# A change to a kernel

A Trainium2 kernel in raw Bass. Each change is traced through the code before it is run; then its result is given, and at the end why.

## The inputs

From the reference program:

~~~python
D_MODEL = 2048
BATCH = 1
SEQ = 256
DEPTH = 1
MEM_LEN = 256
EPS = 1e-6
POOL_WINDOWS = (2, 4, 8, 16)
POOL_GROUP_DIM = D_MODEL // 8
POOL_DIM = POOL_GROUP_DIM * len(POOL_WINDOWS)
HGRN_DK = 128
HGRN_DV = 128
HGRN_HEADS = D_MODEL // 256
HGRN_DIM = HGRN_HEADS * HGRN_DK
MIX_DIM = POOL_DIM + HGRN_DIM
IN_DIM = POOL_DIM + 4 * HGRN_DIM
CHUNK = 64
XATTN_HEADS = 4
XATTN_HEAD_DIM = D_MODEL // XATTN_HEADS
N_GROUPS = 4
EXPERTS_PER_GROUP = 4
N_EXPERTS = N_GROUPS * EXPERTS_PER_GROUP
TOP_K_INNER = 2
D_EXPERT = D_MODEL // 4
DEPTH_2 = 2
GRID_W = 64
D_MIX = D_MODEL
N_MIXERS = 4
D_GROUP = D_MIX // N_MIXERS
HEAD_DIM = 64
N_NA_HEADS = D_GROUP // HEAD_DIM
N_RET_HEADS = D_GROUP // HEAD_DIM
N_FFT_GROUPS = 4
FFT_GROUP_DIM = D_GROUP // N_FFT_GROUPS
NA_KH_MAX = 8
NA_KW = 16
RET_CHUNK = 128
CONV_WIDTH = 31
ROPE_BASE = 10000.0
N_IN_PIECES = 13
D_IN = N_IN_PIECES * D_GROUP
_drawn_inputs = setup_inputs
def setup_inputs(seed=0):
    out = dict(first_inputs(seed))
    for name, value in second_inputs(seed + 1).items():
        if name != "x":
            out[name + "_2"] = value
    return out
def setup_inputs(seed=0):
    import zlib
    import numpy as np
    out = dict(_drawn_inputs(seed))
    spreads = {}
    factors = {'norm_mix': 2.734,
     'pool_scale': 3.293,
     'hgrn_norm': 3.107,
     'norm_xattn': 4.638,
     'norm_mem': 8.0,
     'norm_ffn': 3.586,
     'norm_g_2': 8.0,
     'b_ada_2': 6.231,
     'na_rel_bias_2': 8.0,
     'conv_b_2': 8.0,
     'conv_ln_g_2': 8.0,
     'conv_ln_b_2': 8.0,
     'final_g_2': 5.522}
    for name, (base, spread) in spreads.items():
        noise = np.random.default_rng([zlib.crc32(name.encode()), seed]).standard_normal(out[name].shape)
        drawn = base * np.exp(spread * noise) if base else spread * noise
        out[name] = __import__('jax').numpy.asarray(drawn.astype(out[name].dtype))
    for name, factor in factors.items():
        out[name] = (out[name] * factor).astype(out[name].dtype)
    return out
~~~

## The kernel

This version passes the check below. Parts that the changes do not touch are left out, as marked.

~~~python
from contextlib import ExitStack
import numpy as np
import concourse.bass as bass
from concourse import mybir
F32 = mybir.dt.float32
F16 = mybir.dt.float16
ALU = mybir.AluOpType
ACT = mybir.ActivationFunctionType
AX = mybir.AxisListType
P = 128
T = 256
TT = T // P
D = 2048
KC = D // P
EPS = 1e-6
W_SCALE = 256.0
BLK = 2048
RAW = 4
# ... lines 19 to 21 left out
HEADS = 8
SUB = 32
# ... lines 24 to 30 left out
LAYERS = 2
# ... lines 32 to 34 left out
GRID_W, NA_KW, NA_KH = 64, 16, 8
REL_H, REL_W = 2 * NA_KH - 1, 2 * NA_KW - 1
TAPS = 31
DH = 64
NEG = -1.0e30
def constants():
# ... lines 41 to 45 left out
    norm = 1.0 / np.sqrt(T * P)
    for name, m in (("dft_cos", np.cos(ang) * norm), ("dft_nsin", -np.sin(ang) * norm)):
        out[name] = m.reshape(TT, P, T).transpose(1, 0, 2).reshape(P, TT * T)
    half = DH // 2
# ... lines 50 to 101 left out
def build(nc, A, table, const_at, window_counts, out, dbg=()):
    ctx = ExitStack()
    with ctx:
# ... lines 105 to 107 left out
        def S(name):
            if name not in sems:
                sems[name] = ctx.enter_context(nc.semaphore(name))
            return sems[name]
# ... lines 112 to 121 left out
        XT = sb("XT", [P, KC, T])
        H = sb("H", [P, 2 * BLK])
        xh = H[:, 0:BLK].bitcast(F16).rearrange("p (c t) -> p c t", t=T)
        xl = H[:, BLK:2 * BLK].bitcast(F16).rearrange("p (c t) -> p c t", t=T)
        H0 = H[:, 0:BLK]
        Z = sb("Z", [P, 52, T])
        Y = sb("Y", [P, KC, T])
        W = sb("W", [P, 4 * BLK])
# ... lines 130 to 134 left out
        ones = sb("ones", [P, P])
# ... lines 136 to 140 left out
        MOD = sb("MOD", [P, LAYERS, 3 * KC])
        GAIN = sb("GAIN", [P, KC])
# ... lines 143 to 150 left out
        MB = ctx.enter_context(nc.psum_tensor("MB", [P, 4, 512], F32))
# ... lines 152 to 159 left out
        def col(name, i=0, n=1):
            return PC[:, row_at[name] + i:row_at[name] + i + n]
# ... lines 162 to 165 left out
        Zn = Z[:, 32:48, :]
        SUMS = Z[:, 0:48, :].rearrange("p c t -> p (c t)")
        ADA = W[:, :].rearrange("p (a b n) -> p a b n", b=2, n=BLK)[:, :, 1, :]
        INV = 1.0 / W_SCALE
        def taken(eng, ph, j, i=0):
            b = at[ph][0] + j
            eng.wait_ge(raw_taken[b % RAW], b // RAW + 1 + i)
        def done(eng, ph, j, i=0):
# ... lines 174 to 198 left out
        def _(sp):
# ... lines 200 to 204 left out
            def load(ph, j, src, shape, i=0):
# ... lines 206 to 208 left out
                dst = raw[:, b % RAW, 0:n].rearrange("p (c n) -> p c n", n=shape[-1])
                sp.dma_start(dst, src).then_inc(raw_full[b % RAW], 16)
# ... lines 211 to 226 left out
            def load_moe(j, i, src):
                b = at["moe"][0] + j
                sp.wait_ge(raw_taken[b % RAW], b // RAW + 3 * i)
                dst = raw[:, b % RAW, :].rearrange("p (a c n) -> p a c n", a=1, n=src.shape[-1])
                sp.dma_start(dst, src).then_inc(raw_full[b % RAW], 16)
# ... lines 232 to 254 left out
        def _(gp):
            gp.memset(ones[:, :], 1.0).then_inc(S("fills"), 1)
# ... lines 257 to 282 left out
            src, trailing, fills = u, [], [3]
            def link(ins):
                ins.then_inc(S("fills"), 1)
                fills[0] += 1
            for k in range(4):
                dst = Z[:, 32 + 8 * (k % 2):40 + 8 * (k % 2), :]
                d = 1 << k
                link(gp.tensor_copy(dst[:, 2 * k:, 0:d], src[:, 2 * k:, 0:d]))
                link(gp.tensor_tensor(dst[:, 2 * k:, d:], src[:, 2 * k:, d:], src[:, 2 * k:, 0:T - d], ALU.add))
                gp.wait_ge(S("fills"), fills[0])
                trailing.append(dst[:, 2 * k:2 * k + 2, :])
                src = dst
            count = Z[:, 48:52, :]
            for g in range(4):
                link(gp.tensor_tensor(trailing[g], trailing[g], count[:, g:g + 1, :].broadcast_to([P, 2, T]), ALU.mult))
                gp.wait_ge(S("fills"), fills[0])
                gp.tensor_tensor(Y[:, 2 * g:2 * g + 2, :], trailing[g], u[:, 2 * g:2 * g + 2, :], ALU.subtract).then_inc(S("pooled"), 1)
# ... lines 300 to 310 left out
            bias = W[:, 0:2 * BLK].rearrange("p (q h k) -> p q h k", q=TT, k=T)
            mask = const("na_mask")
            for l in range(LAYERS):
                gp.wait_ge(S("norm_out4"), 4) if l == 0 else gp.wait_ge(S("na_sc"), HEADS * l)
                rb = A["na_rel_bias_2"]
                for h in range(HEADS):
                    for r in range(T // GRID_W):
                        src = bass.AP(rb.tensor, ((l * HEADS + h) * REL_H + NA_KH - 1 - r) * REL_W + NA_KW - GRID_W,
                                      [[1, GRID_W], [REL_W, T // GRID_W], [1, GRID_W]])
                        q = r * GRID_W % P
                        dst = bias[q:q + GRID_W, r * GRID_W // P, h].rearrange("p (a k) -> p a k", k=GRID_W)
                        gp.dma_start(dst, src).then_inc(S("bias_in"), 16)
                gp.wait_ge(S("bias_in"), 16 * HEADS * (T // GRID_W) * (l + 1))
                gp.wait_ge(S("consts"), 16)
                for q in range(TT):
                    gp.tensor_tensor(bias[:, q], bias[:, q], mask[:, None, :].broadcast_to([P, HEADS, T]), ALU.add).then_inc(S("bias_masked"), 1)
        @block.scalar
        def _(act):
            def split(ph, j, i=0):
# ... lines 330 to 332 left out
                act.activation(w_hi[:, s % SPL, :], raw[:, b % RAW, :], ACT.Copy, scale=W_SCALE).then_inc(hi_done, 1)
            def linear(ph, z=None, then=None, steps=()):
                def evict(u, i):
                    done(act, ph, 2 * u + 1, i)
                    act.activation(Z[:, bass.ds(i * 4 + z + 2 * u, 2), :], GB[:, u, :].rearrange("p (c t) -> p c t", t=T),
                                   ACT.Copy, scale=INV).then_inc(bank_free[u], 1)
# ... lines 339 to 355 left out
            def square(n, src, squares=Zn):
                c = 12 if n in EARLY_SUMS else 0
                read_out(act, before.get(n, "w_in"))
                act.activation(squares[:, c:, :], src[:, c:, :], ACT.Square).then_inc(S("norm_sq"), 1)
            def square_early(ph):
                def step():
                    for b in range(2):
                        act.wait_ge(bank_free[b], uses[ph][b] + 3)
                    act.activation(Zn[:, 0:12, :], XT[:, 0:12, :], ACT.Square).then_inc(S("early_sq"), 1)
                return [(4, step)]
            def root(n):
                act.wait_ge(S("norm_var"), n + 1)
                act.activation(nstd, ssum, ACT.Sqrt).then_inc(S("norm_std"), 1)
            def norm_sq(n, src, squares=Zn, ph=None):
                if ph is not None:
                    split(ph, 0)
                square(n, src, squares)
                if ph is not None:
                    split(ph, 1)
                root(n)
            def norm_parts(k, shift=None):
                for g in range(4):
                    act.wait_ge(S("norm_h"), 4 * k + g + 1)
                    if shift is not None:
                        for c in range(4 * g, 4 * g + 4):
                            ins = act.activation(xh[:, c, :], Zn[:, c, :], ACT.Identity, bias=shift(c))
                        ins.then_inc(S("norm_hi"), 1)
                        continue
                    act.activation(xh[:, 4 * g:4 * g + 4, :], Zn[:, 4 * g:4 * g + 4, :], ACT.Copy).then_inc(S("norm_hi"), 1)
            for g in range(8):
                act.wait_ge(S("x_tr"), g + 1)
                act.activation(XT[:, g % 4 * 4:g % 4 * 4 + 4, g // 4 * P:g // 4 * P + P],
                               MB[:, g % 4, :].rearrange("p (c t) -> p c t", t=P), ACT.Copy).then_inc(S("x_t"), 1)
            act.wait_ge(S("x_t"), 8)
            before = {2: "wk", 3: "moe", 4: "z0", 6: "z1", 7: "end"}
            norm_sq(0, XT[:, :, :], ph="w_in")
            for g in range(ROW_TILES):
                act.wait_ge(S("rows_t"), g + 1)
                act.activation(PCt[:, g, :], MB[:, 1 + g % 3, 0:P], ACT.Copy).then_inc(S("cols"), 1)
            act.wait_ge(S("cols"), ROW_TILES)
            act.activation(SM[:, 24:40], col("c_2", 0, 16), ACT.Silu).then_inc(S("c_silu"), 1)
            norm_parts(0)
            F = Z[:, 16:24, :].rearrange("p h t -> p (h t)")
            EO = Z[:, 48:52, :].rearrange("p h t -> p (h t)")
            Y1 = Y[:, 8:16, :].rearrange("p h t -> p (h t)")
            pieces = [n for start, end in IN_ORDER for n in range(start, end)]
            def evict_in(k, u):
                done(act, "w_in", 4 * k + 2 * u + 1)
                c = 4 * pieces[k] + 2 * u
                act.activation(Z[:, c:c + 2, :], GB[:, u, :].rearrange("p (c t) -> p c t", t=T), ACT.Copy, scale=INV).then_inc(bank_free[u], 1)
# ... lines 406 to 445 left out
            for g in range(4):
                act.wait_ge(S("v_tr"), g + 1)
                act.activation(Z[:, 40 + 2 * g:42 + 2 * g, :].rearrange("p c t -> p (c t)"), MB[:, g, :], ACT.Copy).then_inc(S("v_rows"), 1)
            act.activation(Z[:, 32:40, :], Z[:, 32:40, :], ACT.Silu).then_inc(S("g_silu"), 1)
            act.wait_ge(S("pool_mm"), 1)
            for c in range(8):
                act.activation(Y[:, c, :], GB[:, c // 2, c % 2 * T:c % 2 * T + T], ACT.Copy, scale=col("pool_scale", c)).then_inc(S("pool_out"), 1)
            act.wait_ge(S("state_k"), 1)
            for g in range(4):
                act.wait_ge(S("kt_tr"), g + 1)
                act.activation(w0[:, g * 512:g * 512 + 512], MB[:, 2 + g % 2, :], ACT.Copy).then_inc(S("kt_rows"), 1)
            Fh = Z[:, 16:24, :]
            ahead_of("w_out")
            for a in range(TT):
                act.wait_ge(S("o_done"), a + 1)
                act.activation(Fh[:, :, a * P:a * P + P], MB[:, 0:2, :].rearrange("p b (h t) -> p (b h) t", t=P), ACT.Copy).then_inc(S("o_copied"), 1)
# ... lines 462 to 464 left out
            act.activation(xh[:, 0:8, :], Y[:, 0:8, :], ACT.Copy).then_inc(S("mix_hi"), 1)
            act.wait_ge(S("o_ms"), 1)
            act.activation(Z[:, 24:32, :].rearrange("p h t -> p (h t)"), MB[:, :, :].rearrange("p b n -> p (b n)"), ACT.Ln,
                           bias=eps[:, :], scale=1.0 / P).then_inc(S("o_std"), 1)
            act.wait_ge(S("o_std"), 1)
            act.activation(w0, Z[:, 24:32, :].rearrange("p h t -> p (h t)"), ACT.Exp, scale=-0.5).then_inc(S("o_std"), 1)
            for g in (2, 3):
                act.wait_ge(S("hgrn_y"), g - 1)
                act.activation(xh[:, 4 * g:4 * g + 4, :], Y[:, 4 * g:4 * g + 4, :], ACT.Copy).then_inc(S("mix_hi"), 1)
            def mem_columns():
                for g in range(8):
                    act.wait_ge(S("x_tr"), 8 + g + 1)
                    act.activation(Y[:, g % 4 * 4:g % 4 * 4 + 4, g // 4 * P:g // 4 * P + P],
                                   MB[:, g % 4, :].rearrange("p (c t) -> p c t", t=P), ACT.Copy).then_inc(S("x_t"), 1)
            def mem_square():
                act.wait_ge(S("x_t"), 16)
                square(1, Y[:, :, :])
# ... lines 482 to 484 left out
            norm_parts(1)
            split("wk", 1)
            linear("wk", 0, then="wv", steps=[(1, lambda: square(2, XT[:, :, :]))])
            split("wv", 1)
            linear("wv", 16, then="wq", steps=[(2, lambda: root(2))])
            norm_parts(2)
# ... lines 491 to 494 left out
            for g in range(8):
                act.wait_ge(S("xv_tr"), g + 1)
                act.activation(W[:, g * 512:g * 512 + 512], MB[:, 2 + g % 2, :], ACT.Copy).then_inc(S("xv_rows"), 1)
            split("wo", 1)
            for h in range(X_HEADS):
                act.wait_ge(S("x_max"), h + 1)
                for a in range(TT):
                    act.activation(p[:, h, a, :], MB[:, h % 2, a * T:a * T + T], ACT.Exp, bias=NAS[:, 4 * h + a:4 * h + a + 1],
                                   scale=X_DH ** -0.5, accum_out=NAS[:, 4 * h + 2 + a:4 * h + 3 + a]).then_inc(S("x_exp"), 1)
            def x_hi(h):
                act.wait_ge(S("x_y"), 2 * h + 2)
                act.activation(xh[:, 4 * h:4 * h + 4, :], Y[:, 4 * h:4 * h + 4, :], ACT.Copy).then_inc(S("mix_hi"), 1)
            for h in range(X_HEADS):
                act.wait_ge(S("x_ptr"), h + 1)
                act.activation(pT[:, h], MB[:, 2, :].rearrange("p (a k) -> p a k", k=T), ACT.Copy).then_inc(S("x_pt"), 1)
                if h:
                    x_hi(h - 1)
                for b in range(2):
                    act.wait_ge(S("x_o"), 2 * h + b + 1)
                    act.activation(Y[:, 4 * h + 2 * b:4 * h + 2 * b + 2, :], MB[:, b, :].rearrange("p (a k) -> p a k", k=T), ACT.Copy).then_inc(S("x_y"), 1)
            x_hi(3)
            linear("wo", steps=square_early("wo"))
            norm_sq(3, XT[:, :, :], ph="moe")
            norm_parts(3)
            for a in range(TT):
                act.wait_ge(S("r_mm"), 1)
                act.activation(RT[:, 20 * a:20 * a + 20], MB[:, 1, 20 * a:20 * a + 20], ACT.Copy).then_inc(S("r_logits"), 1)
# ... lines 522 to 525 left out
            def spread_weights():
                act.wait_ge(S("r_tr"), 1)
                act.activation(RT[0:16, 136:392], MB[0:16, 1, 0:T], ACT.Copy).then_inc(S("r_t"), 1)
                comb = Y
                for g in range(8):
                    act.wait_ge(S("r_bc"), g + 1)
                    act.activation(comb[:, 2 * g:2 * g + 2, :], MB[:, 2 + g % 2, :].rearrange("p (a k) -> p a k", k=T), ACT.Copy).then_inc(S("comb"), 1)
# ... lines 533 to 538 left out
            def hid_hi(e, u):
                act.wait_ge(S("hid"), e * 2 + u + 1)
                act.activation(hh[:, 2 * u:2 * u + 2, :], hid[:, u], ACT.Copy).then_inc(S("hid_hi"), 1)
# ... lines 542 to 561 left out
                        hid_hi(e, 0)
                    if j == 11:
                        silu(e, 1, 8 + 9, i)
            for j in range(4):
                split("moe", 8 + j, 3 * (N_EXP - 1))
                if j == 1:
                    hid_hi(N_EXP - 1, 1)
            norm_sq(4, XT[:, :, :], Y[:, :, :], ph="z0")
# ... lines 570 to 576 stand in the diff
                norm_parts(4 + l, shift=lambda c: MOD[:, l, c:c + 1])
                ph = f"z{l}"
                def evict(chunk, u, i, j=0):
                    done(act, ph, 2 * u + 1 + j, i)
                    act.activation(Z[:, bass.ds(chunk, 2), :], GB[:, u, :].rearrange("p (c t) -> p c t", t=T),
                                   ACT.Copy, scale=INV).then_inc(bank_free[u], 1)
                def piece(n, i, j, last):
                    if last is not None:
                        split(ph, j, i)
                        split(ph, j + 1, i)
                        evict(last, 1, i, j - 4)
                    split(ph, j + 2, i)
# ... lines 589 to 604 left out
                act.activation(ssum, GB[:, 2, 0:T], ACT.Copy, scale=1.0 / 512).then_inc(S("conv_mean"), 1)
# ... lines 606 to 609 left out
                for k, dst in enumerate((nv, rv)):
                    for a in range(TT):
                        act.wait_ge(S("zv_tr"), 4 * l + 2 * k + a + 1)
                        act.activation(dst[:, a, :], MB[:, 2 * k + a, :], ACT.Copy).then_inc(S("zv_rows"), 1)
# ... lines 614 to 616 left out
                for b in range(4):
                    act.wait_ge(S("fft_ch"), 4 * l + b + 1)
                    act.activation(fa[:, b, :], MB[:, b, :], ACT.Copy).then_inc(S("fft_a"), 1)
                act.wait_ge(S("conv_var"), l + 1)
                act.activation(nstd, GB[:, 3, 0:T], ACT.Sqrt, bias=eps[:, :], scale=1.0 / 512).then_inc(S("conv_std"), 1)
                fy = Z[:, 0:4, :]
                for b in range(2):
                    act.wait_ge(S("fft_tok"), 2 * l + b + 1)
                    act.activation(fy[:, 2 * b:2 * b + 2, :], MB[:, b, :].rearrange("p (a k) -> p a k", k=T), ACT.Copy).then_inc(S("fft_y"), 1)
                act.wait_ge(S("conv_n"), 4 * l + 4)
                act.activation(ca, ca, ACT.Silu).then_inc(S("conv_s"), 1)
                def na_exp(h):
                    pr = w2[:, h % 2 * 512:h % 2 * 512 + 512].rearrange("p (a k) -> p a k", k=T)
                    act.wait_ge(S("na_max"), 8 * l + h + 1)
                    for a in range(TT):
                        act.activation(pr[:, a, :], MB[:, h % 2, a * T:a * T + T], ACT.Exp, scale=DH ** -0.5, bias=NAS[:, 4 * (h % 2) + a:4 * (h % 2) + a + 1],
                                       accum_out=NAS[:, 4 * (h % 2) + 2 + a:4 * (h % 2) + 3 + a]).then_inc(S("na_exp"), 1)
                ahead_of(f"mix{l}")
                def mixed_hi(g, n):
                    act.wait_ge(S("mixed"), 4 * l + n)
                    act.activation(xh[:, 4 * g:4 * g + 4, :], Y[:, 4 * g:4 * g + 4, :], ACT.Copy).then_inc(S("mix_hi"), 1)
                na_exp(0)
                for h in range(HEADS):
# ... lines 640 to 646 left out
                    act.activation(pt, MB[:, 2, :], ACT.Copy).then_inc(S("na_pt"), 1)
# ... lines 648 to 656 left out
                act.activation(Z[:, 8:12, :], ms, ACT.Ln, bias=eps[:, :], scale=1.0 / DH).then_inc(S("ret_std"), 1)
# ... lines 658 to 661 left out
            norm_sq(7, XT[:, :, :])
            for g in range(8):
                act.wait_ge(S("out_tr"), g + 1)
                act.activation(W[:, g * 512:g * 512 + 512], MB[:, g % 4, :], ACT.Copy).then_inc(S("out_rows"), 1)
        @block.vector
        def _(dve):
            steps = [0]
            def link(ins, wait=True):
                steps[0] += 1
                ins.then_inc(S("dve_step"), 1)
                if wait:
                    dve.wait_ge(S("dve_step"), steps[0])
            def split(ph, j, i=0):
                b, s = at[ph][0] + j, at[ph][1] + j
                dve.wait_ge(hi_done, s + 1 + 4 * i)
                dve.scalar_tensor_tensor(w_lo[:, s % SPL, :], raw[:, b % RAW, :], W_SCALE, w_hi[:, s % SPL, :],
                                         ALU.mult, ALU.subtract).then_inc(raw_taken[b % RAW], 1)
            def linear(ph, add=False, gate=None, steps=()):
                def evict(u, i):
                    done(dve, ph, 2 * u + 1, i)
                    if gate is None:
                        x = XT[:, bass.ds(i * 4 + 2 * u, 2), :]
# ... lines 684 to 686 left out
                    for k in range(2):
                        x = XT[:, bass.ds(i * 4 + 2 * u + k, 1), :]
# ... lines 689 to 713 left out
            def sum_early(n):
                def step():
                    dve.wait_ge(S("early_sq"), EARLY_SUMS.index(n) + 1)
                    dve.tensor_reduce(rstd, Zn[:, 0:12, :].rearrange("p c t -> p t c"), AX.X, ALU.add).then_inc(S("early_sum"), 1)
                return [(4, step)]
            def sums(n, squares=Zn):
                dve.wait_ge(S("norm_sq"), n + 1)
                c = 12 if n in EARLY_SUMS else 0
                dve.tensor_reduce(ssum, squares[:, c:, :].rearrange("p c t -> p t c"), AX.X, ALU.add).then_inc(S("norm_sum"), 1)
            def means(n):
                dve.wait_ge(S("norm_ms"), n + 1)
                dve.tensor_scalar(ssum, MB[:, 0, 0:T], 1.0 / D, EPS, ALU.mult, ALU.add).then_inc(S("norm_var"), 1)
            def norm_root(n):
                dve.wait_ge(S("norm_std"), n + 1)
                inverse_root(rstd, nstd, ssum)
                if n == 0:
                    dve.wait_ge(S("cols"), ROW_TILES)
            def apply(n, g, src, gain, dst=Zn, ready="norm_h"):
                for c in range(4 * g, 4 * g + 4):
                    ins = dve.scalar_tensor_tensor(dst[:, c, :], src[:, c, :], gain(c), rstd, ALU.mult, ALU.mult)
                ins.then_inc(S(ready), 1)
            def norm_lo(k, g, shift=None):
                dve.wait_ge(S("norm_hi"), 4 * k + g + 1)
                if shift is not None:
                    for c in range(4 * g, 4 * g + 4):
                        ins = dve.scalar_tensor_tensor(xl[:, c, :], Zn[:, c, :], shift(c), xh[:, c, :], ALU.add, ALU.subtract)
                    ins.then_inc(S("norm_lo"), 1)
                    return
                dve.tensor_tensor(xl[:, 4 * g:4 * g + 4, :], Zn[:, 4 * g:4 * g + 4, :], xh[:, 4 * g:4 * g + 4, :],
                                  ALU.subtract).then_inc(S("norm_lo"), 1)
            def finish_norm(n, src, gain, parts, shift=None, ph=None):
                norm_root(n)
                for half in (0, 2):
                    apply(n, half, src, gain)
                    apply(n, half + 1, src, gain)
                    norm_lo(parts, half, shift)
                    norm_lo(parts, half + 1, shift)
                    if ph is not None and half == 0:
                        split(ph, 1)
            def norm(n, src, gain, parts, shift=None, ph=None):
                if ph is not None:
                    split(ph, 0)
                sums(n)
                means(n)
                finish_norm(n, src, gain, parts, shift, ph)
            def norm_out(n, gain, dst=Zn, squares=Zn, ph=None):
                if ph is not None:
                    split(ph, 0)
                sums(n, squares)
                means(n)
                norm_root(n)
                for g in range(4):
                    apply(n, g, XT, gain, dst, ready=f"norm_out{n}")
                    if ph is not None and g == 1:
                        split(ph, 1)
            norm(0, XT, lambda c: col("norm_mix", c), parts=0, ph="w_in")
            dve.wait_ge(S("cols"), ROW_TILES)
            dve.tensor_tensor(SM[:, 0:8], col("hgrn_lb_logits", 0, 8), col("hgrn_lb_logits", 8, 8), ALU.subtract).then_inc(S("lb_diff"), 1)
            Fh = Z[:, 16:24, :]
            F = Fh.rearrange("p h t -> p (h t)")
            Q = Z[:, 8:16, :].rearrange("p h t -> p (h t)")
            EO = Z[:, 48:52, :].rearrange("p h t -> p (h t)").rearrange("p (g s) -> p g s", s=HALF)
            Y1 = Y[:, 8:16, :].rearrange("p h t -> p (h t)")
# ... lines 777 to 788 left out
            def running(k):
                if k == 0:
                    dve.wait_ge(S("log_f"), 1)
                src, dst = (by_chunk(w) for w in ((F, w1), (w1, F))[k % 2])
                d = 1 << k
                link(dve.tensor_copy(dst[:, :, 0:d], src[:, :, 0:d]), wait=False)
                link(dve.tensor_tensor(dst[:, :, d:], src[:, :, d:], src[:, :, 0:SUB - d], ALU.add))
            def exponents(k):
                if k == 0:
                    dve.tensor_tensor(F.rearrange("p (g s) -> p g s", s=HALF), ah, ah[:, :, HALF // 2 - 1:HALF // 2].broadcast_to([P, 2 * NG, HALF]),
                                      ALU.subtract).then_inc(S("exponents"), 1)
                elif k == 1:
                    dve.wait_ge(S("pooled"), 4)
                    dve.tensor_tensor(EO, a[:, :, HALF + HALF // 2 - 1:HALF + HALF // 2].broadcast_to([P, NG, HALF]), a[:, :, 0:HALF],
                                      ALU.subtract).then_inc(S("exponents"), 1)
                else:
                    dve.tensor_tensor(by_chunk(Y1), a[:, :, SUB - 1:SUB].broadcast_to([P, NG, SUB]), a, ALU.subtract).then_inc(S("exponents"), 1)
# ... lines 806 to 817 left out
            def decay_log():
# ... lines 819 to 822 left out
                link(dve.scalar_tensor_tensor(LG[:, 0:32], LG[:, 0:32], 0.0, um, ALU.min, ALU.subtract))
# ... lines 824 to 883 left out
            dve.tensor_tensor(xl[:, 0:8, :], Y[:, 0:8, :], xh[:, 0:8, :], ALU.subtract).then_inc(S("mix_lo"), 1)
# ... lines 885 to 889 left out
            for g in (2, 3):
                dve.tensor_tensor(Y[:, 4 * g:4 * g + 4, :], Y[:, 4 * g:4 * g + 4, :], chunks(w0)[:, 4 * g - 8:4 * g - 4, :], ALU.mult).then_inc(S("hgrn_y"), 1)
            for g in (2, 3):
                dve.wait_ge(S("mix_hi"), g)
                dve.tensor_tensor(xl[:, 4 * g:4 * g + 4, :], Y[:, 4 * g:4 * g + 4, :], xh[:, 4 * g:4 * g + 4, :], ALU.subtract).then_inc(S("mix_lo"), 1)
# ... lines 895 to 930 left out
            for h in range(X_HEADS):
                dve.wait_ge(S("mix_hi"), 3 + h + 1)
                dve.tensor_tensor(xl[:, 4 * h:4 * h + 4, :], Y[:, 4 * h:4 * h + 4, :], xh[:, 4 * h:4 * h + 4, :], ALU.subtract).then_inc(S("mix_lo"), 1)
# ... lines 934 to 942 left out
            mx, shift, ssm, pg, eq, gsel = v2(40, 1), v2(48, 4), v2(56, 1), v2(58, 1), v2(60, 4), v2(68, 4)
# ... lines 944 to 954 left out
            dve.tensor_tensor(shift, lgg, spread(mx, 4), ALU.subtract).then_inc(S("r_exp_in"), 1)
            dve.wait_ge(S("r_exp"), 1)
            link(dve.tensor_reduce(ssm, shift, AX.X, ALU.add))
# ... lines 958 to 965 left out
            dve.tensor_tensor(gap, m2, m1, ALU.subtract).then_inc(S("r_exp_in"), 1)
# ... lines 967 to 980 left out
            comb = Y
            dve.wait_ge(S("c_silu"), 1)
            dve.wait_ge(S("norm_lo"), 16)
            dve.wait_ge(S("r_mm"), 1)
            def modulate(e, q, first):
                n = e * (N_SUMS // 2) + q // 2
                dve.wait_ge(ada_full[q % 2], n * 16 + 16)
                sums, w = SUMS[:, q * BLK:(q + 1) * BLK], ADA[:, q % 2, :]
                if first:
                    dve.tensor_scalar(sums, w, SM[:, 24:25], None, ALU.mult).then_inc(ada_used[q % 2], 1)
                    return
                dve.wait_ge(ada_used[q % 2], n - (N_SUMS // 2 - 1))
                dve.scalar_tensor_tensor(sums, w, SM[:, bass.ds(e + 24, 1)], sums, ALU.mult, ALU.add).then_inc(ada_used[q % 2], 1)
# ... lines 994 to 1007 left out
            def hid_lo(e, u):
                dve.wait_ge(S("hid_hi"), e * 2 + u + 1)
                dve.tensor_tensor(hl[:, 2 * u:2 * u + 2, :], hid[:, u], hh[:, 2 * u:2 * u + 2, :], ALU.subtract).then_inc(S("hid_lo"), 1)
            def add(d, j, i):
                done(dve, "moe", j + d, i)
                for q in range(2):
                    c, b = 4 * d + 2 * q, (2 * d + q + 2) % 4
                    dve.scalar_tensor_tensor(XT[:, c:c + 2, :], GB[:, b, :].rearrange("p (c t) -> p c t", t=T), INV, XT[:, c:c + 2, :],
# ... lines 1016 to 1050 left out
                lo(8 + j, last)
                if j == 1:
                    make_hid(N_EXP - 1, 1, 7, last)
                    hid_lo(N_EXP - 1, 1)
                if j >= 2:
                    add(j - 2, 8, last)
            add(2, 8, last)
            add(3, 8, last)
            norm_out(4, lambda c: col("norm_final", c), dst=XT, squares=Y, ph="z0")
# ... lines 1060 to 1071 stand in the diff
                split(ph, 3)
                with dve.Fori(1, PIECES - EARLY + 1) as i:
                    for j in range(4):
                        split(ph, j, i)
                pad = TAPS // 2
                link(dve.memset(CU[:, :, 0:pad], 0.0), wait=False)
                link(dve.memset(CU[:, :, pad + T:], 0.0), wait=False)
                dve.wait_ge(S("b_sig"), l + 1)
                link(dve.tensor_tensor(CU[:, :, pad:pad + T], Z[:, 40:44, :], Z[:, 44:48, :], ALU.mult))
# ... lines 1081 to 1083 left out
                for c in range(4):
                    dve.tensor_scalar(ca[:, c, :], CU[:, c, 0:T], col("conv_w_2", l * TAPS * 4 + c), col("conv_b_2", 4 * l + c),
                                      ALU.mult, ALU.add).then_inc(S("tap"), 1)
                def tap(c, k, tail=False):
                    dve.wait_ge(S("tap"), k * 4 + (n_taps + c - 3))
                    x, w = (CU[:, c, k:k + T], col("conv_w_2", (l * TAPS + k) * 4 + c)) if tail else tap_at(c, k)
# ... lines 1090 to 1102 left out
                dve.tensor_tensor(ca, ca, ssum[:, None, :].broadcast_to([P, 4, T]), ALU.subtract).then_inc(S("conv_c"), 1)
# ... lines 1104 to 1116 left out
                for c in range(4):
                    dve.tensor_scalar(ca[:, c, :], ca[:, c, :], col("conv_ln_g_2", 4 * l + c), col("conv_ln_b_2", 4 * l + c), ALU.mult, ALU.add).then_inc(S("conv_n"), 1)
# ... lines 1119 to 1122 left out
                dve.tensor_tensor(Y[:, 0:4, :], MB[:, 2:4, :].rearrange("p b (a k) -> p (b a) k", k=T), Z[:, 4:8, :], ALU.mult).then_inc(S("mixed"), 1)
                def na_gate(c):
                    dve.wait_ge(S("na_o"), 4 * l + c + 1)
                    dve.tensor_tensor(Y[:, 4 + c, :], GB[:, c % 2, 0:T], Z[:, 20 + c, :], ALU.mult).then_inc(S("na_y"), 1)
# ... lines 1127 to 1136 left out
                def mixed_lo(g, n):
                    dve.wait_ge(S("mix_hi"), 7 + 4 * l + n)
                    dve.tensor_tensor(xl[:, 4 * g:4 * g + 4, :], Y[:, 4 * g:4 * g + 4, :], xh[:, 4 * g:4 * g + 4, :], ALU.subtract).then_inc(S("mix_lo"), 1)
# ... lines 1140 to 1177 left out
                dve.tensor_tensor(Y[:, 8:12, :], Y[:, 8:12, :], Z[:, 36:40, :], ALU.mult).then_inc(S("mixed"), 1)
# ... lines 1179 to 1182 left out
        def _(pe):
# ... lines 1184 to 1197 left out
            def linear(ph, parts, steps=()):
                def body(i, first):
                    for j in range(4):
                        s = at[ph][1] + j
                        if first and j < 2 and parts is not None:
                            pe.wait_ge(S(parts[0]), parts[1 + j])
# ... lines 1204 to 1210 left out
            def norm(n):
                early = n in EARLY_SUMS
                if early:
                    pe.wait_ge(S("early_sum"), EARLY_SUMS.index(n) + 1)
                    pe.matmul(MB[:, 0, 0:T], ones[:, :], rstd, start=True, stop=False)
                pe.wait_ge(S("norm_sum"), n + 1)
                pe.matmul(MB[:, 0, 0:T], ones[:, :], ssum, start=not early, stop=True).then_inc(S("norm_ms"), 1)
# ... lines 1218 to 1261 left out
            for t in range(TT):
                for c in range(4):
                    r = slice(SUB * c, SUB * c + SUB)
                    for h in range(HEADS):
                        at_ = h * T + t * P + c * SUB
# ... lines 1267 to 1287 left out
            for t in range(TT):
# ... lines 1289 to 1292 left out
                for c in range(4):
# ... lines 1294 to 1302 left out
                    if n:
                        for h in range(HEADS):
                            ins = pe.matmul(MB[:, h // 4, h % 4 * P + c * SUB:h % 4 * P + c * SUB + SUB], st[:, n % 2, h, :],
                                            Q[:, h, n * SUB:n * SUB + SUB], start=False, stop=True, skip_group_check=True)
                ins.then_inc(S("o_done"), 1)
            pe.wait_ge(S("o_sq"), 1)
            for b in range(4):
                ins = pe.matmul(MB[:, b, :], ones[:, :], Z[:, 2 * b:2 * b + 2, :].rearrange("p h t -> p (h t)"), start=True, stop=True)
# ... lines 1311 to 1315 left out
            linear("w_out", ("mix_lo", 1, 3), steps=[(1, mem_columns), (3, lambda: norm(1))])
            linear("wk", ("norm_lo", 6, 8), steps=[(3, lambda: norm(2))])
            linear("wv", None)
            linear("wq", ("norm_lo", 10, 12))
# ... lines 1320 to 1331 left out
            for h in range(X_HEADS):
                if h >= 2:
                    pe.wait_ge(S("x_exp"), 2 * h - 2)
                for a in range(TT):
                    for c in range(4):
                        ins = pe.matmul(MB[:, h % 2, a * T:a * T + T], Q[:, 4 * h + c, a * P:a * P + P], K[:, 4 * h + c, :],
                                        start=a == 0 and c == 0, stop=c == 3, skip_group_check=True)
                ins.then_inc(S("x_sc"), 1)
            pe.wait_ge(S("xv_rows"), 8)
            for h in range(X_HEADS):
# ... lines 1342 to 1349 left out
                for b in range(2):
# ... lines 1351 to 1354 left out
                    for c in range(2):
                        for k in range(TT):
                            d = h * X_DH + (2 * b + c) * P
                            ins = pe.matmul(MB[:, b, c * T:c * T + T], Vs[:, k, d:d + P], pT[:, h, k, :], start=c == 0 and k == 0, stop=k == 1, skip_group_check=True)
                    ins.then_inc(S("x_o"), 1)
            linear("wo", ("mix_lo", 3 + 2, 3 + 4))
            norm(3)
            pe.wait_ge(S("router_in"), 32)
            for c in range(KC):
                if c % 4 == 0:
                    pe.wait_ge(S("norm_h"), 12 + c // 4 + 1)
                for a in range(TT):
                    ins = pe.matmul(MB[:, 1, 20 * a:20 * a + 20], Zn[:, c, a * P:a * P + P], RW[:, c, :], start=a == 0 and c == 0, stop=c == KC - 1, skip_group_check=True)
            ins.then_inc(S("r_mm"), 1)
            def spread_weights():
# ... lines 1370 to 1375 left out
                for g in range(8):
                    if g >= 2:
                        pe.wait_ge(S("comb"), g - 1)
                    for k in range(2):
                        e = 2 * g + k
                        ins = pe.matmul(MB[:, 2 + g % 2, k * T:k * T + T], ident[0:16, e:e + 1].broadcast_to([16, P]), RT[0:16, 136:392],
                                        start=k == 0, stop=True, skip_group_check=True)
                    ins.then_inc(S("r_bc"), 1)
            pe.wait_ge(S("norm_lo"), 16)
            hh = w2[:, 0:512].bitcast(F16).rearrange("p (c t) -> p c t", t=T)
            hl = w2[:, 512:1024].bitcast(F16).rearrange("p (c t) -> p c t", t=T)
            def half(u, j, i, free):
                for k in range(4):
# ... lines 1389 to 1392 left out
                    product("moe", j + k, i, b, 8, k % 2 * 8, (0, 1), None, (xh, xl), k % 2 == 0, k % 2 == 1).then_inc(block_done[s % SPL], 1)
# ... lines 1394 to 1402 left out
                    last.then_inc(block_done[s % SPL], 1)
            half(0, 0, 0, 0)
            spread_weights()
            half(1, 4, 0, 0)
            with pe.Fori(0, N_EXP - 1) as n:
                i = n * 3
                half(0, 8, i, i + 1)
                down(12, i, n, (i + 2, i + 1))
# ... lines 1411 to 1427 stand in the diff
                def rotate(c):
                    if c >= 2:
                        pe.wait_ge(S("rotated"), 8 * l + c - 1)
                    pe.matmul(GB[:, c % 2, 0:T], rot, Z[:, 24 + c, :], start=True, stop=True).then_inc(S("rot"), 1)
                pe.wait_ge(S("conv_a"), l + 1)
                for c in range(4):
                    ins = pe.matmul(GB[:, 2, 0:T], ones[:, :], ca[:, c, :], start=c == 0, stop=c == 3)
                ins.then_inc(S("conv_sum"), 1)
# ... lines 1436 to 1438 left out
                pe.wait_ge(S("x_ready"), l + 1)
# ... lines 1440 to 1446 left out
                for a in range(TT):
                    for g in range(4):
                        if g % 2 == 0:
                            pe.wait_ge(S("zv_rows"), 4 * l + 2 * a + g // 2 + 1)
                        ins = pe.matmul(MB[:, 2 * a + g // 2, g % 2 * T:g % 2 * T + T], Z[:, g, a * P:a * P + P], const("dft_ch"),
                                        start=g % 2 == 0, stop=True, skip_group_check=True)
# ... lines 1453 to 1457 left out
                for c in range(4):
                    ins = pe.matmul(GB[:, 3, 0:T], ones[:, :], csq[:, c, :], start=c == 0, stop=c == 3)
# ... lines 1460 to 1464 left out
                for g in range(4):
                    for a in range(TT):
                        for k, m in enumerate((dcos, dsin)):
                            ins = pe.matmul(MB[:, g // 2, g % 2 * T:g % 2 * T + T], fa[:, a, g, k * P:k * P + P], m[:, a, :],
                                            start=g % 2 == 0 and a == 0 and k == 0, stop=a == 1 and k == 1, skip_group_check=True)
# ... lines 1470 to 1473 left out
                def small(ph, x, banks, ready):
# ... lines 1475 to 1477 left out
                    for n in range(4):
                        for k in range(4):
                            ins = pe.matmul(banks[:, n // 2, n % 2 * T:n % 2 * T + T], w[:, k, n * P:n * P + P], x[:, k, :],
                                            start=n % 2 == 0 and k == 0, stop=k == 3, skip_group_check=True)
# ... lines 1482 to 1488 left out
                bias = W[:, 0:2 * BLK].rearrange("p (q h k) -> p q h k", q=TT, k=T)
                def na_scores(h):
# ... lines 1491 to 1493 left out
                    for a in range(TT):
                        o = MB[:, h % 2, a * T:a * T + T]
                        pe.matmul(o, const("unflip"), bias[:, a, h, :], start=a == 0, stop=False, skip_group_check=True)
                        ins = pe.matmul(o, Z[r, 8 + c, a * P:a * P + P], Z[r, 12 + c, :], start=False, stop=True, skip_group_check=True)
# ... lines 1498 to 1505 left out
                for h in range(HEADS):
# ... lines 1507 to 1509 left out
                    for a in range(TT):
                        ins = pe.matmul(MB[:, 3, a * T:a * T + T], Z[r, 28 + c, a * P:a * P + P], Z[r, 24 + c, :], start=a == 0, stop=True, skip_group_check=True)
# ... lines 1512 to 1527 left out
                    for k in range(TT):
                        ins = pe.matmul(GB[r, 2 + c % 2, 0:T], rv[:, k, h * DH:h * DH + DH], pw[:, k, :], start=k == 0, stop=k == 1, skip_group_check=True)
# ... lines 1530 to 1590 left out
~~~

## The check

Each version is built for the chip and then run in the instruction-level simulator with its race detector on. The run must end, and the outputs must be finite and agree with the reference within bounds. A version can fail by a data race, a semaphore race, a deadlock, NaN or inf, wrong values, a read of memory that it has not written, or a refusal by the build. The simulator fills memory that was never written with NaN and refuses most reads of bytes that still belong to an earlier tile.

## Change 1, to the kernel above

~~~diff
--- before.py
+++ after.py
@@ -570,7 +570,8 @@
             for l in range(LAYERS):
                 if l:
                     split(f"z{l}", 0)
-                act.wait_ge(S("x_ready"), l + 1)
+                if l == 0:
+                    act.wait_ge(S("norm_out4"), 4)
                 norm_sq(5 + l, XT[:, :, :])
                 if l:
                     split(f"z{l}", 1)
@@ -1060,12 +1061,15 @@
             for l in range(LAYERS):
                 read_out(dve, f"z{l}")
                 if l == 0:
-                    dve.wait_ge(S("ada"), LAYERS)
-                    link(dve.tensor_tensor(MOD[:, :, :].rearrange("p l c -> p (l c)"), MB[:, 1, 0:LAYERS * 3 * KC], col("b_ada_2", 0, LAYERS * 3 * KC), ALU.add))
+                    dve.wait_ge(S("ada"), 2)
+                    link(dve.tensor_tensor(MOD[:, 0, :], MB[:, 1, 0:3 * KC], col("b_ada_2", 0, 3 * KC), ALU.add))
                 link(dve.scalar_tensor_tensor(GAIN[:, :], MOD[:, l, KC:2 * KC], 1.0, col("norm_g_2", KC * l, KC), ALU.add, ALU.mult))
                 link(dve.tensor_scalar(MOD[:, l, 2 * KC:], MOD[:, l, 2 * KC:], INV, None, ALU.mult))
                 dve.sem_inc(S("x_ready"), 1)
                 norm(5 + l, XT, lambda c: GAIN[:, c:c + 1], parts=4 + l, shift=lambda c: MOD[:, l, c:c + 1], ph=f"z{l}" if l else None)
+                if l == 0:
+                    dve.wait_ge(S("ada"), 4)
+                    link(dve.tensor_tensor(MOD[:, 1, :], MB[:, 2, 0:3 * KC], col("b_ada_2", 3 * KC, 3 * KC), ALU.add))
                 ph = f"z{l}"
                 late = 4 * (PIECES - EARLY)
                 split(ph, 2)
@@ -1411,17 +1415,21 @@
                 half(1, 16, i, i + 3)
             used = 3 * (N_EXP - 1) + 1
             down(8, 3 * (N_EXP - 1), N_EXP - 1, (used, used))
-            def modulation(start, end):
+            def modulation(l, start, end):
                 for n in range(start, end):
-                    ins = pe.matmul(MB[:, 1, n:n + 1], SUMS[:, n * P:n * P + P], ones[:, 0:1], start=n == 0, stop=True, skip_group_check=True)
+                    at_ = (l * 3 * KC + n) * P
+                    ins = pe.matmul(MB[:, 1 + l, n:n + 1], SUMS[:, at_:at_ + P], ones[:, 0:1], start=n == 0, stop=True, skip_group_check=True)
                 ins.then_inc(S("ada"), 1)
             for j in range(2):
                 pe.wait_ge(ada_used[j], N_EXP * N_SUMS // 2)
-            modulation(0, 2 * KC)
+            modulation(0, 0, KC)
             norm(4)
-            modulation(2 * KC, LAYERS * 3 * KC)
+            modulation(0, KC, 3 * KC)
+            modulation(1, 0, KC)
             for l in range(LAYERS):
                 norm(5 + l)
+                if l == 0:
+                    modulation(1, KC, 3 * KC)
                 linear(f"z{l}", ("norm_lo", 18 + 4 * l, 20 + 4 * l))
                 read_out(pe, f"fft{l}")
                 rot = const("rot")
~~~

### Trace

1. The hunks, in order.
 - ACT: the per-layer wait on `x_ready` becomes `norm_out4 >= 4` for l = 0 only. It gates `norm_sq(5 + l, ...)`, which reads XT and writes Zn.
 - DVE: `ada >= LAYERS` becomes `ada >= 2`. The bias add covers only MOD[:, 0, :] from MB bank 1, 48 columns. After `norm(5)` a new wait `ada >= 4` and an add fill MOD[:, 1, :] from MB bank 2.
 - PE: `modulation` takes a layer, reads SUMS at block 48l + n and writes bank 1 + l. There are now four calls, each adding 1 to `ada`. The fourth, `modulation(1, KC, 3 * KC)`, stands after `norm(5)`.

2. Shapes and banks. LAYERS*3*KC = 96, and SUMS is Z[:, 0:48, :] flattened, 48*256 = 12288 columns, which is 96 blocks of 128. Old block n fed flat column n of MOD, l-major, so 48l + n is the right block. Layer 0 uses blocks 0..47 and layer 1 blocks 48..95. `col("b_ada_2", 3 * KC, 3 * KC)` is the second half of the bias, which matches.

3. Does the split leave stale PSUM accumulation? For l = 1 the first matmul is n = 0 with start=True in bank 2. The Trainium skill's PSUM page says such a matmul clears the written-bits over the bank for the quadrants written. The output spans 128 partitions, so all quadrants are cleared. Columns 1..47 then find clear bits and overwrite. The fourth call starts at n = 16 with start=False, and nothing printed between uses bank 2: `norm(5)` writes bank 0. The values land in separate columns, so this part is sound.

4. Do PE and DVE meet in one bank? Increments of `ada`: `modulation(0, 0, KC)` gives 1, `modulation(0, KC, 3 * KC)` gives 2, `modulation(1, 0, KC)` gives 3, and the fourth call gives 4. When DVE passes `ada >= 2`, bank 1 is finished and PE is writing bank 2. The later add on bank 2 waits for 4, the last increment into it. `means(5)` reads bank 0 after `norm_ms` reaches 6. There is no bank conflict here.

5. Can the waits lock? PE's `norm(5)` needs `norm_sum` 6, which needs `norm_sq` 6 from ACT, which needs `norm_out4` 4 from DVE's `norm_out(4)`. DVE's `ada >= 2` depends only on PE work before `norm(5)`. The fourth call has no wait of its own and precedes `linear("z0")`, so `ada` reaches 4 without anything from the DVE code behind the `ada >= 4` wait. The chain is acyclic.

6. Which Z bytes does the early square touch? `square(n, src, squares=Zn)` writes `squares[:, c:, :]`, and `Zn = Z[:, 32:48, :]`. Chunk 32 begins at column 32*256 = 8192, which is block 64. So Zn is exactly SUMS blocks 64..95. For n = 5 either all 16 chunks are written or, if 5 were in EARLY_SUMS (a left-out line), chunks 12 to 15.
 The first three modulation calls read blocks 0..15, 16..47 and 48..63, which are chunks 0..31. The square, now freed from `x_ready`, does not touch them. Those reads are safe against it.

7. What does the fourth call read? With l = 1, n = 16 gives at_ = (48 + 16)*128 = 64*128 = 8192. A middle n = 32 gives block 80, chunk 40. The last n = 47 gives block 95, chunk 47. The range is all of Zn. Before the change, `modulation(2 * KC, LAYERS * 3 * KC)` read these blocks ahead of `norm(5)`, and ACT's `x_ready` wait (behind `ada >= 2` on DVE) kept the square off until then. Both protections are gone.

8. Is the square ordered with this read? PE's `norm(5)` waits on `norm_sum` 6, DVE's reduce waits on `norm_sq` 6, and ACT increments that on the Square. The square therefore completes first, and the fourth call reads squares of XT in place of the ada sums. At best, MOD[:, 1, 16:48], layer 1's gain and gate, would be computed from wrong data.

9. Is anything else writing Zn at that time? `norm(5)` on PE increments `norm_ms` to 6 at its matmul, which stands ahead of the 32 matmuls of the fourth call. DVE then runs `means(5)`, waits for `norm_std`, runs `inverse_root`, and calls `apply(5, 0, ...)`: `dve.scalar_tensor_tensor(dst[:, c, :], ...)` with dst = Zn. Its waits are on `norm_ms` and `norm_std` only, and none covers the fourth call. The first wait for `ada >= 4` comes after all of `norm(5)`. PE likewise has no wait between `norm(5)` and the fourth call; its `norm_lo` waits come in `linear("z0")`.
 So PE's reads of Z chunks 32..47 and DVE's writes of the same chunks have no order between them. This is a read against write race in SBUF, on every schedule as far as semaphores go. The 32 matmuls and the short statistic chain also start from the same event, so overlap in time is plausible.

10. Remaining places. ACT lost `x_ready >= 2` for l = 1. Before the square, `read_out(act, before.get(6, ...))` with "z1" stands, but its body is left out, so whether it covers DVE's last update of XT cannot be settled here. ACT's shift reads MOD[:, 0, c:c + 1] only behind `norm_h`, which DVE increments after its MOD add. The DVE write of MOD[:, 1, :] is disjoint from those reads. PE's later `x_ready` wait still has its `sem_inc`.

11. Weighing. Two faults share one cause, the fourth modulation call reading Zn after it is reused. The wrong values would show only in outputs. The unordered PE read against DVE's `apply` writes is met during the run by the race detector, so it should be reported first. The forecast is a data race on Z[:, 32:48, :], with wrong values as the result if it were not reported.

Verdict before the run: it fails with a data race (chance of passing: 3 in 100).

### Result

The version failed with a data race.

~~~text
RaceCondition: Single-core race (core 0)
WRITE(Z) without proper synchronization with prior op READ(Z) which is PE instruction #15587, but this WRITE is only synchronized with PE instructions through #15586.
Prior Instruction I-9706 :  PE Matmult out=[dt.float32@MB_set+1040:[[2048, 128], [1, 1]]] in=[dt.float32@ones_set:[[128, 128], [1, 1]], dt.float32@Z_set+8192:[[13312, 128], [1, 128]]] start_tensor_calc=False stop_tensor_calc=True tile_size=(128, 128) tile_position=(0, 0) 
Current Instruction I-3501 : DVE TensorScalarPtr wait:S[dve_step]>=102 out=[dt.float32@Z_set+8192:[[13312, 128], [1, 256]]] in=[dt.float32@XT_set:[[4096, 128], [1, 256]], dt.float32@GAIN_set:[[16, 128], [1, 1]], dt.float32@NS_set+512:[[768, 128], [1, 256]]] op0=AluOpType.mult reverse0=False op1=AluOpType.mult reverse1=False apply_transpose=False is_tensor_scalar_addr=False is_scalar_tensor_tensor=True is_tensor_tensor_scan=False negate_second_output=False 
~~~

## Trying a fix

Step 9 found it, with step 8 for the values: I-9706 is the fourth call's first matmul, reading `Z_set+8192` into bank 2 column 16 (1040). It is PE #15587; I-3501, DVE's first `apply(5, ...)` write there, is synchronised only through #15586, the `norm(5)` matmul.

~~~diff
--- before.py
+++ after.py
@@ -573,5 +573,5 @@
                 if l == 0:
                     act.wait_ge(S("norm_out4"), 4)
-                norm_sq(5 + l, XT[:, :, :])
+                norm_sq(5 + l, XT[:, :, :], Zn if l else Y[:, :, :])
                 if l:
                     split(f"z{l}", 1)
@@ -752,9 +752,11 @@
                     if ph is not None and half == 0:
                         split(ph, 1)
-            def norm(n, src, gain, parts, shift=None, ph=None):
+            def norm(n, src, gain, parts, shift=None, ph=None, squares=Zn, ada=0):
                 if ph is not None:
                     split(ph, 0)
-                sums(n)
+                sums(n, squares)
                 means(n)
+                if ada:
+                    dve.wait_ge(S("ada"), ada)
                 finish_norm(n, src, gain, parts, shift, ph)
             def norm_out(n, gain, dst=Zn, squares=Zn, ph=None):
@@ -1067,5 +1069,6 @@
                 link(dve.tensor_scalar(MOD[:, l, 2 * KC:], MOD[:, l, 2 * KC:], INV, None, ALU.mult))
                 dve.sem_inc(S("x_ready"), 1)
-                norm(5 + l, XT, lambda c: GAIN[:, c:c + 1], parts=4 + l, shift=lambda c: MOD[:, l, c:c + 1], ph=f"z{l}" if l else None)
+                norm(5 + l, XT, lambda c: GAIN[:, c:c + 1], parts=4 + l, shift=lambda c: MOD[:, l, c:c + 1], ph=f"z{l}" if l else None,
+                     squares=Zn if l else Y, ada=0 if l else 4)
                 if l == 0:
                     dve.wait_ge(S("ada"), 4)
~~~

The squares of norm 5 go to Y, whose norm 4 squares DVE has reduced before `norm_out4`, so Zn keeps the sums. DVE waits for `ada` 4 before `apply`, after the `norm_sum` that PE needs, so no cycle forms. Left-out users of Y are a risk. So is the dropped layer 1 `x_ready` wait, though `norm_sq(7)` already relies on `read_out` in the same way. Both risks look small. Chance of passing: 88 in 100.

The patched version passed the check.

The run confirms that the patched version, which was not run on a chip, passes the check. The patch cures both harms: Y takes layer 0's squares, and `apply` waits for the fourth call's reads. The wait stands before `norm_root(5)`, so `inverse_root` is held behind those reads without need; a wait after it would do. The second `ada >= 4` wait is now redundant. What the forecast says of `read_out` rests on its left-out body.

## Why change 1 failed

The deciding rule comes from the message: a write needs an order after an earlier read of the same bytes by another engine. Before the change, `modulation(2 * KC, LAYERS * 3 * KC)` stood ahead of `norm(5)`, whose `norm_ms` DVE awaits before it writes Zn, and ACT's `x_ready` wait held the square back.

On a chip. The harm is real there: the Trainium skill's overview says engines run in parallel unless a semaphore orders them. The code also orders the Square over Zn before the fourth call, so sums still needed are overwritten; this was not run on a chip.

The trace in hindsight. Step 9 decided it, resting on step 7's 64*128 = 8192. Its statement that DVE's waits are on `norm_ms` and `norm_std` only is not exact: the message shows `dve_step>=102` on the write. That semaphore counts DVE's own steps and orders nothing against the PE reads, so the conclusion holds. The failing run leaves open step 8's overwritten sums, since the race stopped it first. That fault follows from the `norm_sq`, `norm_sum` order in the code, and the patched version lacks it because layer 0's squares go to Y. A wait in DVE alone would have left it. Whether 5 is in EARLY_SUMS is left out; for the failing version it decides whether the Square of `norm_sq(5)` overwrites 16 or 4 chunks. Step 10 left the body of `read_out` open. The patched version also goes without the `x_ready` wait on ACT, and the simulator raised no objection there, which settles nothing about the chip.

To carry over. When a read of an aliased buffer is moved past a signal that releases another engine, map both views to columns and check that every write to that range which must follow the read, here the squares and then the normalized output, is still ordered after it.
